# A change to a kernel

A Trainium2 kernel in Tile. Each change is traced through the code before it is run; then its result is given, and at the end why.

## The inputs

From the reference program:

~~~python
D_MODEL = 1024
BATCH = 1
SEQ = 2048
DEPTH = 2
GRID_W = 64
CTX_LEN = 256
N_MIXERS = 3
NORM_EPS = 1e-6
A_WIDTH = 2 * D_MODEL
A_CHUNK = 128
A_GROUPS = 8
B_WIDTH = 2 * D_MODEL
B_WINDOWS = (2, 4, 8, 16)
B_GROUP_W = B_WIDTH // len(B_WINDOWS)
C_HEAD_DIM = 64
C_Q_HEADS = D_MODEL // C_HEAD_DIM
C_KV_HEADS = C_Q_HEADS // 4
C_GROUP = C_Q_HEADS // C_KV_HEADS
C_QW = C_Q_HEADS * C_HEAD_DIM
C_KVW = C_KV_HEADS * C_HEAD_DIM
C_WINDOW = 128
C_BLOCK = 128
ROPE_THETA = 10000.0
kernel_name = 'hybrid_gmlp_pool_swa_prefix_dit'
_first_inputs = setup_inputs
_narrow_inputs = setup_inputs
~~~

The reference program's inputs, by name, type and shape:

~~~text
x: float32 [1, 2048, 1024]
c: float32 [1, 1024]
ctx: float32 [1, 256, 1024]
c_ctx: float32 [1024]
ada_w: float32 [2, 1024, 3072]
ada_b: float32 [2, 3072]
norm_g: float32 [2, 1024]
final_g: float32 [1024]
gmlp_w_in: float32 [1, 1024, 6144]
gmlp_vnorm_g: float32 [1, 2048]
gmlp_vnorm_b: float32 [1, 2048]
gmlp_w_s: float32 [1, 8, 128, 128]
gmlp_b_s: float32 [1, 8, 128]
gmlp_w_out: float32 [1, 2048, 1024]
pool_w_in: float32 [1, 1024, 4096]
pool_w_grp: float32 [1, 4, 512, 512]
pool_scale: float32 [1, 2048]
pool_w_out: float32 [1, 2048, 1024]
attn_w_in: float32 [0, 1024, 2560]
attn_sink: float32 [0, 16]
attn_w_out: float32 [0, 1024, 1024]
~~~

## The kernel

This version passes the check below.

~~~python
from collections import deque
from contextlib import ExitStack
from functools import partial
import numpy as np
import concourse.bass as bass
import concourse.tile as tile
from concourse import mybir
from concourse.masks import make_identity
from concourse._compat import with_exitstack
F32 = mybir.dt.float32
F32R = mybir.dt.float32r
AF = mybir.ActivationFunctionType
ALU = mybir.AluOpType
P = 128
D = 1024
L = 2048
KD = D // P
NC = 16
TB = 512
W2 = 2 * TB
WIN = (2, 4, 8, 16)
EPS = 1e-6
SMALL = (("c", KD), ("ada_b0", 24), ("ada_b1", 24), ("norm_g0", KD), ("norm_g1", KD),
         ("vn_g", NC), ("vn_b", NC), ("pool_scale", NC), ("final_g", KD))
NPAIR = 10
LAST = ((W2 - 8, 388), (W2 + 380, 388), (W2 + 768, 256))
class Stream:
    LEAD = 4
    def __init__(self):
        self.jobs, self.ready, self.loaded, self.made, self.ahead = [], {}, 0, 0, 3
    def add(self, *jobs):
        self.jobs.extend(jobs)
        return list(range(len(self.jobs) - len(jobs), len(self.jobs)))
    def make(self, n=1):
        for _ in range(n):
            while self.loaded < min(len(self.jobs), self.made + 1 + self.LEAD):
                load = self.jobs[self.loaded][0]
                if load is not None:
                    load()
                self.loaded += 1
            if self.made < len(self.jobs):
                self.ready[self.made] = self.jobs[self.made][1]()
                self.made += 1
    def get(self, i):
        self.make(max(0, i + self.ahead + 1 - self.made))
        return self.ready[i]
@with_exitstack
def hybrid_kernel(ctx: ExitStack, tc: tile.TileContext, a: dict):
    nc = tc.nc
    cst = ctx.enter_context(tc.tile_pool(name="cst", bufs=1))
    big = ctx.enter_context(tc.tile_pool(name="big", bufs=1))
    pair_pool = ctx.enter_context(tc.tile_pool(name="pair", bufs=NPAIR))
    raw_pool = ctx.enter_context(tc.tile_pool(name="raw", bufs=4))
    sp = ctx.enter_context(tc.tile_pool(name="sp", bufs=2))
    ps = ctx.enter_context(tc.tile_pool(name="ps", bufs=8, space=bass.MemoryType.PSUM))
    dram = ctx.enter_context(tc.tile_pool(name="dram", bufs=1, space=bass.MemoryType.DRAM))
    wf_d = dram.tile([8, 2, P, 2, 4, P], F32, name="wf_d")
    t_d = dram.tile([2, 8, 2, P, W2], F32, name="t_d")
    x1_d = dram.tile([KD, P, L], F32, name="x1_d")
    x2_d = dram.tile([KD, P, W2], F32, name="x2_d")
    s_d = dram.tile([NC, P, L], F32, name="s_d")
    y_d = dram.tile([NC, P, L], F32, name="y_d")
    mx_d = dram.tile([NC, P, L], F32, name="mx_d")
    gs_d = dram.tile([NC, P, L], F32, name="gs_d")
    hs_d = dram.tile([4, 4, P, TB], F32, name="hs_d")
    bt_d = dram.tile([P, L], F32, name="bt_d")
    BIG = {"A": 6, "V": 4, "Q": 2, "X": 2}
    def bigtile(tag, dtype=F32R, name="big"):
        return big.tile([P, W2 * 2], dtype, name=name, tag=tag, bufs=BIG[tag])
    wk = None
    WK = {}
    def work(tag, width=512):
        return wk.tile([P, WK[tag][0]], F32, name=tag, tag=tag, bufs=WK[tag][1])[:, 0:width]
    def bank(name="ps"):
        return ps.tile([P, 512], F32, name=name, tag="ps")
    def part(pair, *idx):
        return tuple(t[idx] for t in pair)
    every = slice(None)
    def mm3(out, w, x, first, last):
        nc.tensor.matmul(out, w[0], x[0], start=first, stop=False)
        nc.tensor.matmul(out, w[0], x[1], start=False, stop=False)
        nc.tensor.matmul(out, w[1], x[0], start=False, stop=last)
    def put(pair, src):
        nc.scalar.copy(pair[0], src)
        nc.vector.tensor_sub(pair[1], src, pair[0].bitcast(F32))
    side = deque()
    def do_side(n=1000):
        for _ in range(min(n, len(side))):
            side.popleft()()
    st = Stream()
    def st_load(dst, src):
        st.last = nc.sync.dma_start(dst, src).ins
    def load(dst, src):
        with tc.issue_after(st.last):
            nc.sync.dma_start(dst, src)
    def new_pair():
        return (pair_pool.tile([P, 512], F32R, name="whi", tag="whi"),
                pair_pool.tile([P, 512], F32R, name="wlo", tag="wlo"))
    def raw_tile():
        return raw_pool.tile([P, W2], F32, name="raw", tag="raw")
    def split(src):
        p = new_pair()
        put(p, src)
        return p
    def half_jobs(src, step=W2):
        box = []
        def load():
            box.append(raw_tile())
            for o in range(0, W2, step):
                st_load(box[0][:, o:o + step], src()[:, o:o + step])
        return (load, lambda: split(box[0][:, 0:512])), (None, lambda: split(box[0][:, 512:W2]))
    def halves(src, step=W2):
        return st.add(*half_jobs(src, step))
    ORDER = (1, 2, 4, 6, 7, 5, 3)
    def unit_jobs(q):
        m = {}
        def load():
            r1, r2 = r = [raw_tile(), raw_tile()]
            for kh in range(2):
                st_load(r[kh], q(kh))
            m["b"] = r1[:, 0:512], r1[:, 512:W2], r2[:, 0:512], r2[:, 512:W2]
        def j1():
            return split(m["b"][0])
        def j2():
            return split(m["b"][2])
        def j4():
            b11, b12, b21, b22 = m["b"]
            nc.vector.tensor_sub(b11, b12, b11)
            m["t2"] = work("t2")
            nc.vector.tensor_sub(m["t2"], b22, b11)
            nc.vector.tensor_sub(b21, b21, m["t2"])
            return split(b21)
        def j7():
            b11, b12, b21, b22 = m["b"]
            nc.vector.tensor_sub(b12, b22, b12)
            return split(b12)
        return [(load, j1), (None, j2), (None, j4), (None, lambda: split(m["t2"])), (None, j7),
                (None, lambda: split(m["b"][0])), (None, lambda: split(m["b"][3]))]
    def unit_jobs_made(m, c, q):
        src = ((q, 0, 0), (q, 1, 0), (t_d, 1, 0), (t_d, 1, 1), (t_d, 0, 1), (t_d, 0, 0), (q, 1, 1))
        jobs, box = [], []
        for i, (t, kh, nh) in enumerate(src):
            o = (i % 2) * 512
            def load(i=i, o=o, t=t, kh=kh, nh=nh):
                if i % 2 == 0:
                    box.append(raw_tile())
                src = t_d[m, c, kh] if t is t_d else q(kh)
                st_load(box[-1][:, o:o + 512], src[:, nh * 512:nh * 512 + 512])
            jobs.append((load, lambda i=i, o=o: split(box[i // 2][:, o:o + 512])))
        return jobs
    def two_units(u, g, mixed):
        n = 3 if mixed else len(ORDER)
        i = st.add(*u[:n], *g[:n], *u[n:], *g[n:])
        m = len(ORDER) + n
        return dict(zip(ORDER, i[:n] + i[2 * n:m])), dict(zip(ORDER, i[n:2 * n] + i[m:]))
    def wf(c, kh):
        return wf_d[c, kh].rearrange("p h k n -> p (h k n)")
    def half_job(src):
        box = []
        def load():
            box.append(raw_tile()[:, 0:512])
            st_load(box[0], src())
        return st.add((load, lambda: split(box[0])))[0]
    def fusion_jobs(g):
        rhs, lhs = [], [[], []]
        for kh in range(2):
            for cc in range(4):
                if kh == 0 and cc % 2 == 0:
                    rhs += halves(lambda cc=cc: a["pool_grp"][g, cc // 2], 512 if g == 0 and cc == 0 else W2)
                lhs[kh].append(half_job(lambda kh=kh, cc=cc: a["pool_wpT"][g, cc, :, kh * 512:kh * 512 + 512]))
        return rhs, lhs
    def v_jobs():
        return [[j for i in range(4) for j in halves(lambda n=n, i=i: a["g_wv"][n, i])] for n in range(4)]
    def ug_jobs():
        return [two_units(unit_jobs(lambda kh, c=c: a["g_wu"][c, kh]), unit_jobs(lambda kh, c=c: a["g_wg"][c, kh]), c == 0)
                for c in range(8)]
    def y0_job(c, b):
        box = []
        def load():
            box.append(work("s"))
            st_load(box[0], y_d[c, :, b * TB:(b + 1) * TB])
        return load, lambda: split(box[0])
    def c_jobs(y, w):
        jobs = []
        for c in range(0, NC, 2):
            h = [half_jobs(lambda c=c: w[c]) for c in (c, c + 1)]
            i = st.add(y(c), h[0][0], y(c + 1), h[1][0], h[0][1], h[1][1])
            jobs.append(((i[0], i[2]), (i[1], i[3]), (i[4], i[5])))
        return jobs
    def c0_jobs(b):
        return c_jobs(lambda c: y0_job(c, b), a["g_wo"])
    def y1_job(c, t0, n, pair):
        box = []
        def load():
            for src in (mx_d, gs_d):
                box.append(work("g", n))
                st_load(box[-1], src[c, :, t0:t0 + n])
        def make():
            mx, gs = box
            nc.vector.scalar_tensor_tensor(mx, mx, psc[:, c:c + 1], gs, ALU.mult, ALU.mult)
            p = pair()
            put(p, mx)
            return p
        return load, make
    def c1_jobs(t0, n):
        return c_jobs(lambda c: y1_job(c, t0, n, lambda: part(new_pair(), every, slice(0, n))), a["p_wo"])
    def c2_jobs(t0, n):
        held = []
        def y(c):
            def pair():
                if c % 4 == 0:
                    tag = ("V", "V", "Q", "X")[c // 4]
                    held.append((bigtile(tag), bigtile(tag)))
                return part(held[c // 4], every, slice((c % 4) * 512, (c % 4) * 512 + n))
            return st.add(y1_job(c, t0, n, pair))
        def w(c, h):
            return [half_job(lambda: a["p_wo"][c][:, h * 512:h * 512 + 512])]
        ys, ws = [], [[], []]
        for c in range(NC):
            ys += y(c)
            ws[0] += w(c, 0)
        for c in range(NC):
            ws[1] += w(c, 1)
        return ys, ws
    jf = [fusion_jobs(g) for g in range(4)]
    jv = [v_jobs() for _ in range(2)]
    jug = [ug_jobs()]
    jc0 = [c0_jobs(0)]
    jv += [v_jobs() for _ in range(2)]
    jc0.append(c0_jobs(1))
    jug.append(ug_jobs())
    jc0 += [c0_jobs(2), c0_jobs(3)]
    def pg_jobs():
        return [two_units(unit_jobs_made(0, c, partial(wf, c)),
                          unit_jobs_made(1, c, lambda kh, c=c: a["p_wg"][c, kh]), False) for c in range(8)]
    FIRST = ((0, 508), (508, 508))
    jpg = [pg_jobs()]
    jc1 = [c1_jobs(*s) for s in FIRST]
    jpg.append(pg_jobs())
    jc2 = [c2_jobs(*s) for s in LAST]
    l0_stack = ExitStack()
    wk = l0_stack.enter_context(tc.tile_pool(name="wk0", bufs=1))
    WK.update(g=(512, 9), s=(512, 4), th=(512, 2), t2=(512, 2), ra=(512, 1), x=(512, 3))
    st.ahead = 4
    st.get(0)
    smalls = cst.tile([P, sum(w for _, w in SMALL)], F32, name="smalls")
    nc.gpsimd.dma_start(smalls, a["smalls"])
    small, o = {}, 0
    for name, w in SMALL:
        small[name] = smalls[:, o:o + w]
        o += w
    c_sb, vg, vb, psc, fg = (small[n] for n in ("c", "vn_g", "vn_b", "pool_scale", "final_g"))
    ada_b = [small[f"ada_b{i}"] for i in range(2)]
    norm_g = [small[f"norm_g{i}"] for i in range(2)]
    ident = cst.tile([P, P], F32, name="ident")
    make_identity(nc, ident)
    ones = cst.tile([P, P], F32, name="ones")
    nc.gpsimd.memset(ones, 1.0)
    nhalf = cst.tile([P, 4], F32, name="nhalf")
    nc.gpsimd.memset(nhalf, -0.5)
    for t in (vg, vb, psc):
        nc.gpsimd.tensor_scalar_mul(t, t, 0.5)
    warm = bank("warm")
    for i in range(10):
        nc.tensor.matmul(warm[:, 0:P], ones, ones, start=True, stop=True)
    th8 = cst.tile([P, KD], F32, name="th8")
    nc.scalar.activation(th8, c_sb, AF.Tanh, scale=0.5)
    cond = cst.tile([P, KD], F32, name="cond")
    nc.vector.scalar_tensor_tensor(cond, th8, 1.0, c_sb, ALU.add, ALU.mult)
    nc.vector.tensor_scalar_mul(cond, cond, 0.5)
    mod = [cst.tile([P, 24], F32, name=f"mod{i}") for i in range(2)]
    acol = [cst.tile([P, KD], F32, name=f"acol{i}") for i in range(2)]
    def ahead(n, fetch, places=2):
        got = []
        def get(i):
            while len(got) < min(n, i + 1 + places):
                got.append(fetch(len(got)))
            return got[i]
        return get
    def ada_steps(i, g0, ng, raw, acc_tile):
        box = []
        cols = slice(g0 * P, (g0 + ng) * P)
        def fetch(k):
            r = raw()[:, 0:ng * P]
            load(r, a["ada_w"][i, k, :, cols])
            return r
        row = ahead(KD, fetch)
        def step(k):
            if k == 0:
                box.append(acc_tile())
            acc = box[0][:, 0:ng * P]
            r = row(k)
            if k == 0:
                nc.vector.tensor_scalar_mul(acc, r, cond[:, 0:1])
            else:
                nc.vector.scalar_tensor_tensor(acc, r, cond[:, k:k + 1], acc, ALU.mult, ALU.add)
        def last():
            acc = box[0]
            pm = bank("pm")
            for m in range(ng):
                nc.tensor.matmul(pm[:, m:m + 1], acc[:, m * P:(m + 1) * P], ones[:, 0:1], start=True, stop=True)
            s = slice(g0, g0 + ng)
            nc.vector.tensor_add(mod[i][:, s], pm[:, 0:ng], ada_b[i][:, s])
            if g0 < 16 <= g0 + ng:
                nc.vector.scalar_tensor_tensor(acol[i], mod[i][:, KD:2 * KD], 1.0, norm_g[i], ALU.add, ALU.mult)
        return [partial(row, 0)] + [partial(step, k) for k in range(KD)] + [last]
    def ada_late(i, *gs):
        return [f for g in gs for f in ada_steps(i, g, 4, lambda: work("x"), lambda: work("ra"))]
    def rsqrt(out, v, tmp):
        pw, cols = v.shape
        power = nc.gpsimd.tensor_tensor(out, v, nhalf[:pw, 0:cols], ALU.pow).ins
        nc.vector.tensor_mul(tmp, out, out)
        nc.vector.tensor_mul(tmp, tmp, v)
        nc.vector.tensor_scalar(tmp, tmp, -0.5, 1.5, ALU.mult, ALU.add)
        nc.vector.tensor_mul(out, out, tmp)
        return power
    class Rms:
        def __init__(self, n, acc, sq):
            self.n, self.acc_tag, self.sq_tag = n, acc, sq
        def square(self, x, first):
            n = self.n
            if first:
                self.acc = work(self.acc_tag, n)
                nc.scalar.activation(self.acc, x, AF.Square)
            else:
                sq = work(self.sq_tag, n)
                nc.scalar.activation(sq, x, AF.Square)
                nc.vector.tensor_add(self.acc, self.acc, sq)
        def root(self):
            n = self.n
            nt = (n + P - 1) // P
            pc = bank("pss")
            for t in range(nt):
                w = min(P, n - t * P)
                nc.tensor.matmul(pc[:w, t:t + 1], self.acc[:, t * P:t * P + w], ones[:, 0:1], start=True, stop=True)
            msq = sp.tile([P, 4], F32, name="msq")
            self.r = sp.tile([P, 4], F32, name="r0")
            tmp = sp.tile([P, 4], F32, name="r1")
            for lo_t, hi_t, w in ((0, n // P, P), (n // P, nt, n % P)):
                if hi_t > lo_t:
                    s = slice(lo_t, hi_t)
                    nc.vector.tensor_scalar(msq[:w, s], pc[:w, s], 1.0 / D, EPS, ALU.mult, ALU.add)
                    self.pow = rsqrt(self.r[:w, s], msq[:w, s], tmp[:w, s])
        def diagonals(self):
            n = self.n
            self.dg = []
            for o in range(0, n, P):
                w = min(P, n - o)
                dg = self.acc[:w, o:o + w]
                nc.vector.tensor_scalar_mul(dg, ident[:w, :w], self.r[:w, o // P:o // P + 1])
                self.dg.append(dg)
        def spread(self, keep=False):
            n = self.n
            pr = bank("pr")
            for t, dg in enumerate(self.dg):
                w = min(P, n - t * P)
                nc.tensor.matmul(pr[:, t * P:t * P + w], ones[:w, :], dg, start=True, stop=True)
            if keep:
                self.out = pr[:, 0:n]
                return
            self.out = sp.tile([P, 512], F32, name="rrow", tag="rrow", bufs=2)[:, 0:n]
            nc.scalar.copy(self.out, pr[:, 0:n])
        def steps(self, row):
            def step(d):
                self.square(row(d), d == 0)
            return [partial(step, d) for d in range(KD)] + [self.root, self.diagonals, self.spread]
    def src0(b):
        return lambda d: a["xT"][d, :, b * TB:(b + 1) * TB]
    def src1(b):
        return lambda d: x1_d[d, :, b * TB:(b + 1) * TB]
    def fetched_rms(src, n, acc, sq, wait=0):
        rms = Rms(n, acc, sq)
        def fetch(d):
            x = work(sq, n)
            load(x, src(d))
            return x
        row = ahead(KD, fetch)
        def step(d):
            x = row(d)
            if d == 0:
                rms.square(x, True)
            else:
                nc.scalar.activation(x, x, AF.Square)
                nc.vector.tensor_add(rms.acc, rms.acc, x)
        pause = [lambda: None] * wait
        return rms, ([partial(row, 0)] + [partial(step, d) for d in range(KD)] + pause
                     + [rms.root] + pause + [rms.diagonals] + pause + [rms.spread])
    QN = {"A11": ("A", 0), "A12": ("A", 0), "A22": ("A", 0), "A21": ("Q", 0),
          "S1": ("V", 0), "S3": ("V", 0), "S2": ("Q", 0), "S4": ("X", 0)}
    class Rows:
        def __init__(self, i, src, rms):
            self.i, self.src, self.rms, self.q = i, src, rms, {}
        def quarter(self, name, k):
            if name not in self.q:
                tag = QN[name][0]
                self.q[name] = (bigtile(tag, name=name), bigtile(tag, name=name))
            return part(self.q[name], every, slice(k * 512, k * 512 + 512))
        def fetch(self, half, d, tile_of):
            x = tile_of()
            load(x, self.src[half](d))
            return x
        def modulate(self, half, d, x):
            i = self.i
            nc.vector.tensor_mul(x, x, self.rms[half].out)
            nc.scalar.activation(x, x, AF.Identity, bias=mod[i][:, d:d + 1], scale=acol[i][:, d:d + 1])
        def half_steps(self, half, rows=None):
            row = rows.__getitem__ if rows is not None else ahead(KD, lambda d: self.fetch(half, d, lambda: work("g")))
            def step(d):
                x = row(d)
                self.modulate(half, d, x)
                put(self.quarter(f"A{half + 1}{d // 4 + 1}", d % 4), x)
            return [partial(row, 0)] + [partial(step, d) for d in range(KD)]
        def sum_steps(self, tile_of, quarters=()):
            xs = {}
            def fetch(k):
                if quarters:
                    xs[k] = [self.fetch(h, kh * 4 + k, tile_of) for h in range(2) for kh in range(2)]
            def mods(k):
                if not quarters:
                    xs[k] = []
                    for name in ("A11", "A12", "A21", "A22"):
                        hi, lo = self.quarter(name, k)
                        xs[k].append(tile_of())
                        nc.vector.tensor_add(xs[k][-1], hi.bitcast(F32), lo.bitcast(F32))
                    return
                if k < 3:
                    fetch(k + 1)
                for j, x in enumerate(xs[k]):
                    self.modulate(j // 2, (j % 2) * 4 + k, x)
            def one(k):
                h11, h12, h21, h22 = xs[k]
                for name, x in (("A11", h11), ("A12", h12), ("A22", h22)):
                    if name in quarters:
                        put(self.quarter(name, k), x)
                s = h22
                nc.vector.tensor_add(s, h21, h22)
                put(self.quarter("S1", k), s)
            def two(k):
                h11, h12, h21, s = xs[k]
                nc.vector.tensor_sub(s, s, h11)
                put(self.quarter("S2", k), s)
                nc.vector.tensor_sub(h21, h11, h21)
                put(self.quarter("S3", k), h21)
            def three(k):
                h11, h12, h21, s = xs[k]
                nc.vector.tensor_sub(h12, h12, s)
                put(self.quarter("S4", k), h12)
            return [partial(fetch, 0)] + [partial(f, k) for k in range(4) for f in (mods, one, two, three)]
        def early_sums(self):
            def make(k):
                x = []
                for name in ("A11", "A12", "A21", "A22"):
                    hi, lo = self.quarter(name, k)
                    x.append(work("g"))
                    nc.vector.tensor_add(x[-1], hi.bitcast(F32), lo.bitcast(F32))
                h11, h12, h21, h22 = x
                nc.vector.tensor_add(h22, h21, h22)
                nc.vector.tensor_sub(h21, h11, h21)
                nc.vector.tensor_sub(h11, h22, h11)
                nc.vector.tensor_sub(h12, h12, h11)
                for j, t in enumerate((h11, h21, h22, h12)):
                    nc.gpsimd.dma_start(hs_d[j, k], t)
            names = [(name, j, k) for j, name in enumerate(("S2", "S3", "S1", "S4")) for k in range(4)]
            def fetch(i):
                x = work("x")
                load(x, hs_d[names[i][1], names[i][2]])
                return x
            row = ahead(len(names), fetch)
            def take(i):
                x = row(i)
                put(self.quarter(names[i][0], names[i][2]), x)
            return [partial(make, k) for k in range(4)], [partial(row, 0)] + [partial(take, i) for i in range(len(names))]
        def operand(self, name):
            return [self.quarter(name, k) for k in range(4)]
    NAME = {1: "A11", 6: "S2", 2: "A12", 7: "S3", 4: "A22", 5: "S1", 3: "S4"}
    def unit(rows, idx, dest, done):
        o11, o12, o21, o22 = dest
        held = []
        def step(pn, pace=1):
            w = st.get(idx[pn])
            x = rows.operand(NAME[pn])
            b = bank("pu")
            for k in range(4):
                mm3(b, part(w, every, slice(k * P, (k + 1) * P)), x[k], k == 0, k == 3)
            if pn == 1:
                nc.scalar.copy(o12, b)
            elif pn == 2:
                nc.vector.tensor_add(o11, o12, b)
                done(0)
            elif pn == 4:
                held.append(b)
            elif pn == 6:
                nc.vector.tensor_add(o12, o12, b)
            elif pn == 7:
                nc.vector.tensor_add(o22, o12, b)
                nc.vector.tensor_add(o21, o22, held[0])
                done(2)
            elif pn == 5:
                nc.vector.tensor_add(o22, o22, b)
                nc.vector.tensor_add(o12, o12, b)
                done(3)
            else:
                nc.vector.tensor_add(o12, o12, b)
                done(1)
            do_side(pace)
        return step
    def fuse(g):
        rhs, lhs = jf[g]
        stores = []
        for kh in range(2):
            pf = [bank("pf") for _ in range(4)]
            for cc in range(4):
                x = st.get(rhs[cc])
                w = st.get(lhs[kh][cc])
                for k in range(4):
                    mm3(pf[k], part(w, every, slice(k * P, (k + 1) * P)), x, cc == 0, cc == 3)
                do_side(1 if g < 3 else 5)
            t = bigtile("QAVV"[g], F32, "fst")
            for kk in range(4):
                dst = t[:, kk * 512:kk * 512 + 512]
                nc.scalar.copy(dst, pf[kk])
                stores.append(partial(
                    nc.gpsimd.dma_start,
                    wf_d[(g % 2) * 4:(g % 2) * 4 + 4, kh, :, g // 2, kk, :].rearrange("j p n -> p j n"),
                    dst.rearrange("p (j n) -> p j n", j=4)))
        return stores
    def sum_quarters(m, c, q):
        box = []
        def fetch():
            for kh in range(2):
                for o in (0, 512):
                    box.append(work("g"))
                    load(box[-1], q(kh)[:, o:o + 512])
        def sums():
            b11, b12, b21, b22 = box
            nc.vector.tensor_sub(b11, b12, b11)
            nc.vector.tensor_sub(b12, b22, b12)
            nc.vector.tensor_sub(b22, b22, b11)
            nc.vector.tensor_sub(b21, b21, b22)
            for j in range(4):
                nc.gpsimd.dma_start(t_d[m, c, j // 2, :, (j % 2) * 512:(j % 2) * 512 + 512], box[j])
        return [fetch, sums]
    def paired(jobs):
        f = [g for t in jobs for g in t]
        return f[:1] + [g for i in range(1, len(f) - 1, 2) for g in (f[i + 1], f[i])] + f[-1:]
    xb = []
    def row_start(d):
        if d == len(xb):
            xb.append(work("g"))
            load(xb[d], src0(0)(d))
        return xb[d]
    rms0 = [Rms(TB, "ra", "x")]
    ada = ada_steps(0, 0, 16, lambda: bigtile("V", F32, "araw"), lambda: bigtile("X", F32, "aacc"))
    rs = rms0[0].steps(row_start)
    rows = Rows(0, [src0(0), src0(1)], rms0)
    rest = lambda: None
    side.extend([ada[0], rs[0], rs[1], ada[1], rs[2], rest, ada[2], rs[3], rs[4], ada[3], rs[5], rest, ada[4], rs[6], rs[7], rest, ada[5],
                 rest, ada[6], rs[8], rest, ada[7], rs[9], rest, ada[8], rs[10], ada[9]] + rows.half_steps(0, xb))
    def late(f):
        with tc.issue_after(rms0[0].pow):
            f()
    for g in range(4):
        stores = fuse(g)
        side.extend(partial(late, f) for f in stores)
    do_side()
    def spatial_steps(first):
        box = []
        def fetch():
            box.extend((bigtile("X", F32, "bt"), bigtile("X", F32, "wsT")[:, 0:W2]))
            load(box[1], a["w_sT"])
            if not first:
                load(box[0], bt_d)
        def make():
            bt, wsT = box
            bsb = raw_tile()
            load(bsb, a["b_s"].broadcast_to([P, 8 * P]))
            nc.gpsimd.tensor_scalar_mul(bsb, bsb, 0.5)
            for q in range(2):
                pw = bank("pw")
                nc.tensor.matmul(pw, ones, wsT[:, q * 512:q * 512 + 512], start=True, stop=True)
                for g in range(4 * q, 4 * q + 4):
                    for c in (2 * g, 2 * g + 1):
                        nc.vector.scalar_tensor_tensor(
                            bt[:, c * P:(c + 1) * P], pw[:, (g % 4) * P:(g % 4 + 1) * P], vb[:, c:c + 1],
                            bsb[:, g * P:(g + 1) * P], ALU.mult, ALU.add)
            nc.gpsimd.dma_start(bt_d, bt)
        return box, [fetch, make] if first else [fetch]
    def a_phase(b, rows, sgu):
        st.ahead = 2
        half = b % 2
        h = rows.operand(f"A{half + 1}1") + rows.operand(f"A{half + 1}2")
        v = [bigtile("V", F32, "v") for _ in range(4)]
        bst = [sp.tile([P, 4, 6], F32, name="bst", tag="bst", bufs=4) for _ in range(4)]
        pace = (len(side) + 13) // 14
        for n in range(4):
            for t in range(4):
                pv = bank("pv")
                for k in range(KD):
                    w = st.get(jv[b][n][k])
                    mm3(pv, part(h[k], every, slice(t * P, (t + 1) * P)), w, k == 0, k == KD - 1)
                    if t == 3 and k < 6 and n < 3:
                        st.make()
                nc.scalar.activation(v[t][:, n * 512:(n + 1) * 512], pv, AF.Gelu_apprx_tanh)
                nc.vector.bn_stats(bst[t][:, n, :], v[t][:, n * 512:(n + 1) * 512])
                if n == 3:
                    mv = sp.tile([P, 2], F32, name="mv", tag="mv", bufs=2)
                    nc.vector.bn_aggr(mv, bst[t].rearrange("p a b -> p (a b)"))
                    ve = sp.tile([P, 1], F32, name="ve", tag="ve", bufs=2)
                    nc.vector.tensor_scalar_add(ve, mv[:, 1:2], EPS)
                    rs = sp.tile([P, 1], F32, name="rs", tag="rs", bufs=2)
                    rt = sp.tile([P, 1], F32, name="rt", tag="rt", bufs=2)
                    rsqrt(rs, ve, rt)
                    sh = sp.tile([P, 1], F32, name="sh", tag="sh", bufs=2)
                    nc.vector.tensor_scalar(sh, mv[:, 0:1], rs, -1.0, ALU.mult, ALU.mult)
                    nc.vector.tensor_scalar(v[t][:, 0:W2], v[t][:, 0:W2], mv[:, 0:1], rs, ALU.subtract, ALU.mult)
                    nc.scalar.activation(v[t][:, W2:2 * W2], v[t][:, W2:2 * W2], AF.Identity, bias=sh, scale=rs)
                do_side(pace)
        do_side()
        bt, wsT = sgu
        for c0 in (0, 8):
            pb = [bank("psp") for _ in range(8)]
            for ts in ((0, 1, 2), (3,)):
                for i, p in enumerate(pb):
                    c = c0 + i
                    for t in ts:
                        nc.tensor.matmul(p[:, t * P:(t + 1) * P], v[t][:, c * P:(c + 1) * P],
                                         wsT[:, (c // 2) * P:(c // 2 + 1) * P], start=True, stop=True)
                    if ts[0] == 3:
                        s = work("g")
                        nc.vector.scalar_tensor_tensor(
                            s.rearrange("p (t m) -> p t m", t=4), p.rearrange("p (t m) -> p t m", t=4), vg[:, c:c + 1],
                            bt[:, c * P:(c + 1) * P].rearrange("p (o m) -> p o m", o=1).broadcast_to([P, 4, P]),
                            ALU.mult, ALU.add)
                        eng = nc.gpsimd if i % 2 else nc.scalar
                        eng.dma_start(s_d[c, :, b * TB:(b + 1) * TB], s)
    def b_phase0(bb, rows, pace):
        st.ahead = 4
        pos = lambda c, j: (c + 8 * (j % 2), bb * W2 + (j // 2) * TB)
        for c in range(8):
            gu = [work("g") for _ in range(4)]
            u = unit(rows, jug[bb][c][0], gu, lambda j: nc.scalar.activation(gu[j], gu[j], AF.Gelu_apprx_tanh))
            if c > 0:
                for pn in ORDER:
                    u(pn)
            gt = [work("g") for _ in range(4)]
            ss = {}
            for j in (0, 2, 3, 1):
                cc, t0 = pos(c, j)
                ss[j] = work("s")
                load(ss[j], s_d[cc, :, t0:t0 + TB])
            def gate(j):
                cc, t0 = pos(c, j)
                s, th = ss[j], work("th")
                nc.scalar.activation(th, gt[j], AF.Tanh, scale=0.5)
                nc.vector.scalar_tensor_tensor(th, th, 1.0, gt[j], ALU.add, ALU.mult)
                nc.vector.tensor_mul(s, s, gu[j])
                nc.vector.tensor_mul(s, s, th)
                nc.gpsimd.dma_start(y_d[cc, :, t0:t0 + TB], s)
            g = unit(rows, jug[bb][c][1], gt, gate)
            if c > 0:
                for pn in ORDER:
                    g(pn)
                continue
            for pns, n in ((ORDER[:3], pace), (ORDER[3:], 1)):
                for f in (u, g):
                    for pn in pns:
                        f(pn, n)
        do_side()
    def residual(d, x, po, gate, turns=True):
        g = gate[:, 16 + d:17 + d]
        if d % 2 == 0 or not turns:
            nc.vector.scalar_tensor_tensor(x, po, g, x, ALU.mult, ALU.add)
        else:
            t = work("th", x.shape[1])
            nc.scalar.activation(t, po, AF.Copy, scale=g)
            nc.vector.tensor_add(x, x, t)
    def c_phase(jobs, t0, n, x_src, gate, tag, store):
        st.ahead = 4
        po = []
        pace = (len(side) + NC - 5) // (NC - 4)
        def fetch(d):
            x = work("x" if d % 5 < 3 else tag, n)
            load(x, x_src[d, :, t0:t0 + n])
            return x
        row = ahead(KD, fetch, 4)
        for c2, (iy, *iw) in enumerate(jobs):
            for d in range(KD):
                if c2 == 0:
                    po.append(bank("po"))
                for j in range(2):
                    w, y = st.get(iw[d // 4][j]), st.get(iy[j])
                    mm3(po[d][:, 0:n], part(w, every, slice((d % 4) * P, (d % 4 + 1) * P)), y,
                        c2 + j == 0, c2 + j == NC // 2)
                if d % 4 == 3:
                    do_side(pace)
            if c2 == NC // 2 - 2:
                row(0)
        for d in range(KD):
            x = row(d)
            residual(d, x, po[d][:, 0:n], gate)
            nc.gpsimd.dma_start(store[d, :, t0:t0 + n], x)
    def c_phase0(b):
        c_phase(jc0[b], b * TB, TB, a["xT"], mod[0], "s", x1_d)
    tsum = [sum_quarters(1, c, lambda kh, c=c: a["p_wg"][c, kh]) for c in range(8)]
    tsum += [sum_quarters(0, c, partial(wf, c)) for c in range(8)]
    sgu, spatial = spatial_steps(True)
    rms, steps = fetched_rms(src0(1), TB, "ra", "x", 3)
    rms0.append(rms)
    side.extend(spatial[:1] + steps + rows.half_steps(1) + spatial[1:])
    do_side(2)
    a_phase(0, rows, sgu)
    early, sums = rows.early_sums()
    side.extend(early + ada_late(0, 16, 20))
    a_phase(1, rows, sgu)
    rms0 = []
    for b in (2, 3):
        rms, steps = fetched_rms(src0(b), TB, "ra", "x", 5)
        rms0.append(rms)
        side.extend(steps)
    side.extend(ada_late(1, 0, 4, 8))
    side.extendleft(reversed(sums))
    b_phase0(0, rows, 3)
    rows = Rows(0, [src0(2), src0(3)], rms0)
    side.extend(rows.half_steps(0) + paired(tsum[0:3]))
    c_phase0(0)
    sgu, spatial = spatial_steps(False)
    side.extend(spatial + rows.half_steps(1) + paired(tsum[3:6]))
    do_side(2)
    a_phase(2, rows, sgu)
    side.extend(paired(tsum[6:10]))
    a_phase(3, rows, sgu)
    side.extend(rows.sum_steps(lambda: work("g")) + paired(tsum[10:12]))
    c_phase0(1)
    rms1 = []
    for b in (0, 1):
        rms, steps = fetched_rms(src1(b), TB, "ra", "x", 8)
        rms1.append(rms)
        side.extend(steps)
    side.extend(ada_late(1, 12, 16, 20))
    b_phase0(1, rows, 1)
    side.extend(paired(tsum[12:16]))
    c_phase0(2)
    rows = Rows(1, [src1(0), src1(1)], rms1)
    side.extend(rows.sum_steps(lambda: work("g"), ("A11", "A12", "A22")))
    c_phase0(3)
    do_side()
    l0_stack.close()
    wk = ctx.enter_context(tc.tile_pool(name="wk1", bufs=1))
    WK.update(pc=(1048, 3), sw=(1048, 2), g=(512, 6), th=(512, 1), ra=(512, 1), x=(512, 3))
    keep = cst.tile([P, NC, 16], F32, name="keep")
    edge_l = cst.tile([P, 4, 8], F32, name="edge_l")
    edge_r = cst.tile([P, 4, 8], F32, name="edge_r")
    for i, w in enumerate(WIN):
        for t in range(w // 2):
            nc.gpsimd.memset(edge_l[:, i, t:t + 1], w / (t + w // 2))
        for t in range(w // 2 - 1):
            nc.gpsimd.memset(edge_r[:, i, t:t + 1], w / (w - 1 - t))
    def pool_steps(bb, c, pc):
        lo, no = (16, W2 - 8) if bb == 0 else (8, W2 + 8)
        gi = c // 4
        win = WIN[gi]
        box = [pc, 1, lo - win // 2 + 1, lo + no + win // 2 - 1]
        steps = []
        def add():
            cur, width, a0, a1 = box
            dst = work("sw", 1048)
            if width == 1:
                nc.vector.tensor_add(dst[:, a0:a1], cur[:, a0 - 1:a1 - 1], cur[:, a0:a1])
            else:
                hh = width // 2
                a0, a1 = a0 + hh, a1 - hh
                nc.vector.tensor_add(dst[:, a0:a1], cur[:, a0 - hh:a1 - hh], cur[:, a0 + hh:a1 + hh])
            box[:] = [dst, 2 * width, a0, a1]
        def last():
            cur = box[0]
            if bb == 0:
                nc.vector.tensor_mul(cur[:, lo:lo + win // 2], cur[:, lo:lo + win // 2], edge_l[:, gi, :win // 2])
            elif win > 2:
                e, m = lo + no, win // 2 - 1
                nc.vector.tensor_mul(cur[:, e - m:e], cur[:, e - m:e], edge_r[:, gi, :m])
            mx = cur[:, lo:lo + no]
            nc.vector.scalar_tensor_tensor(mx, mx, 1.0 / win, pc[:, lo:lo + no], ALU.mult, ALU.subtract)
            t0 = 0 if bb == 0 else W2 - 8
            nc.gpsimd.dma_start(mx_d[c, :, t0:t0 + no], mx)
        w = 1
        while w < win:
            steps.append(add)
            w *= 2
        return steps + [last]
    def b_phase1(bb, rows):
        st.ahead = 4
        for c in range(8):
            pcs = [work("pc", 1048) for _ in range(2)]
            for pc, cc in zip(pcs, (c, c + 8)):
                if bb == 0:
                    nc.gpsimd.memset(pc[:, 0:16], 0.0)
                else:
                    nc.gpsimd.tensor_copy(pc[:, 0:16], keep[:, cc, :])
                    nc.gpsimd.memset(pc[:, 1040:1048], 0.0)
            dest = [pcs[j % 2][:, 16 + (j // 2) * TB:16 + (j // 2) * TB + TB] for j in range(4)]
            def pooled(j):
                if j == 1 or j == 2:
                    i = j % 2
                    cc = c + 8 * i
                    if bb == 0:
                        nc.gpsimd.tensor_copy(keep[:, cc, :], pcs[i][:, 1024:1040])
                    side.extendleft(reversed(pool_steps(bb, cc, pcs[i])))
            u = unit(rows, jpg[bb][c][0], dest, pooled)
            for pn in ORDER:
                u(pn)
            gt = [work("g") for _ in range(4)]
            def gate(j):
                cc, t0 = c + 8 * (j % 2), bb * W2 + (j // 2) * TB
                th = work("th")
                nc.scalar.activation(th, gt[j], AF.Tanh, scale=0.5)
                nc.vector.scalar_tensor_tensor(gt[j], th, 1.0, gt[j], ALU.add, ALU.mult)
                nc.gpsimd.dma_start(gs_d[cc, :, t0:t0 + TB], gt[j])
            g = unit(rows, jpg[bb][c][1], gt, gate)
            for pn in ORDER:
                g(pn, 2)
        do_side()
    def final_out(rms, x, d, t0, n, eng):
        nc.vector.scalar_tensor_tensor(x, x, fg[:, d:d + 1], rms.out, ALU.mult, ALU.mult)
        eng.dma_start(a["out"][d, :, t0:t0 + n], x)
    b_phase1_side = []
    rms1 = []
    for b in (2, 3):
        rms, steps = fetched_rms(src1(b), TB, "ra", "x", 8)
        rms1.append(rms)
        b_phase1_side += steps
    side.extend(b_phase1_side)
    b_phase1(0, rows)
    rows = Rows(1, [src1(2), src1(3)], rms1)
    wide = []
    def half_wide():
        if not wide:
            t = work("pc", 1048)
            wide.extend((t[:, 524:524 + 512], t[:, 0:512]))
        return wide.pop()
    sums = rows.sum_steps(half_wide, ("A11", "A12", "A22"))
    side.extend(sums[:8])
    c_phase(jc1[0], *FIRST[0], x1_d, mod[1], "g", x2_d)
    side.extend(sums[8:])
    c_phase(jc1[1], *FIRST[1], x1_d, mod[1], "g", x2_d)
    def final_steps(t0, n):
        src = lambda d: x2_d[d, :, t0:t0 + n]
        rms, steps = fetched_rms(src, n, "ra", "x", 5)
        def fetch(d):
            x = work("x", n)
            load(x, src(d))
            return x
        row = ahead(KD, fetch)
        return steps + [(lambda d=d: final_out(rms, row(d), d, t0, n, nc.gpsimd)) for d in range(KD)]
    for s in FIRST:
        side.extend(final_steps(*s))
    b_phase1(1, rows)
    st.ahead = 4
    for j, (t0, n) in enumerate(LAST):
        iy, iw = jc2[j]
        tiles = [work(tag, 1048) for tag in ("pc", "pc", "pc", "sw")]
        xt = [tiles[d // 2][:, (d % 2) * n:(d % 2) * n + n] for d in range(KD)]
        rms = Rms(n, "ra", "x")
        last = j == len(LAST) - 1
        for dh in range(2):
            for d in range(4 * dh, 4 * dh + 4):
                nc.scalar.dma_start(xt[d], x1_d[d, :, t0:t0 + n])
            po = [bank("po") for _ in range(4)]
            for c in range(0, NC, 2):
                for i in range(4):
                    for cc in (c, c + 1):
                        mm3(po[i][:, 0:n], part(st.get(iw[dh][cc]), every, slice(i * P, (i + 1) * P)), st.get(iy[cc]),
                            cc == 0, cc == NC - 1)
                    if i % 2:
                        do_side(1)
            for i in range(4):
                d = 4 * dh + i
                residual(d, xt[d], po[i][:, 0:n], mod[1], not last)
                rms.square(xt[d], d == 0)
        do_side()
        engs = (nc.sync, nc.scalar) if last else (nc.gpsimd, nc.gpsimd)
        pause = [] if last else [lambda: None] * 3
        side.extend(pause + [rms.root] + pause + [rms.diagonals] + pause + [partial(rms.spread, last)]
                    + [partial(final_out, rms, xt[d], d, t0, n, engs[d % 2]) for d in range(KD)])
    do_side()
def _layouts(i):
    def cols(v):
        return v.reshape(-1, P).T
    w = i["gmlp_w_in"][0]
    pw = i["pool_w_in"][0]
    def quarters(m):
        return m.reshape(2, 4, P, 2, 8, P).transpose(4, 0, 2, 3, 1, 5).reshape(8, 2, P, W2)
    r = {
        "xT": i["x"][0].T.reshape(KD, P, L),
        "ada_w": i["ada_w"].reshape(2, KD, P, 3 * D),
        "g_wu": quarters(w[:, 0:2048]),
        "g_wv": w[:, 2048:4096].reshape(4, 2, P, 4, 512).transpose(3, 0, 2, 1, 4).reshape(4, 4, P, W2),
        "g_wg": quarters(w[:, 4096:6144]),
        "g_wo": i["gmlp_w_out"][0].reshape(NC, P, D),
        "w_sT": i["gmlp_w_s"][0].transpose(2, 0, 1).reshape(P, 8 * P),
        "b_s": i["gmlp_b_s"][0].reshape(1, 8 * P),
        "pool_wpT": pw[:, 0:2048].T.reshape(4, 4, P, W2),
        "pool_grp": i["pool_w_grp"][0].reshape(4, 2, 2, P, 512).transpose(0, 1, 3, 2, 4).reshape(4, 2, P, W2),
        "p_wg": quarters(pw[:, 2048:4096]),
        "p_wo": i["pool_w_out"][0].reshape(NC, P, D),
    }
    s = {"c": i["c"][0], "vn_g": i["gmlp_vnorm_g"][0], "vn_b": i["gmlp_vnorm_b"][0],
         "pool_scale": i["pool_scale"][0], "final_g": i["final_g"]}
    for j in range(2):
        s[f"ada_b{j}"], s[f"norm_g{j}"] = i["ada_b"][j], i["norm_g"][j]
    r["smalls"] = np.concatenate([cols(s[name]) for name, _ in SMALL], axis=1)
    return r
def kernel(**inputs):
    import numpy as _np
    import concourse.bacc as _bacc
    import concourse.tile as _tile
    from concourse import mybir as _mybir
    from concourse.bass_utils import run_bass_kernel_spmd as _run
    nc = _bacc.Bacc("TRN2", target_bir_lowering=False, num_devices=1, dynamic_dma_scratch_size=4096)
    arrays, aps = {}, {}
    for name, v in _layouts({k: _np.asarray(v) for k, v in inputs.items()}).items():
        v = _np.ascontiguousarray(v)
        arrays[f"in_{name}"] = v
        aps[name] = nc.dram_tensor(f"in_{name}", v.shape, _mybir.dt.from_np(v.dtype), kind="ExternalInput").ap()
    aps["out"] = nc.dram_tensor("out_0", (KD, P, L), F32, kind="ExternalOutput").ap()
    with _tile.TileContext(nc) as tc:
        hybrid_kernel(tc, aps)
    r = _run(nc, [arrays], core_ids=[0])
    out = r.results[0]["out_0"]
    return _np.ascontiguousarray(out.reshape(D, L).T)[None]
~~~

## The check

Each version is built for the chip and then run in the instruction-level simulator with its race detector on. The run must end, and the outputs must be finite and agree with the reference within bounds. A version can fail by a data race, a semaphore race, a deadlock, NaN or inf, wrong values, a read of memory that it has not written, or a refusal by the build. The simulator fills memory that was never written with NaN and refuses most reads of bytes that still belong to an earlier tile. Tile gives a tile its slot at its first write; tiles of one tag take their slots in the order in which the code first writes them, while other ready work may be reordered; a deadlock over slots is found when the kernel is built.

## Change 1, to the kernel above

~~~diff
--- before.py
+++ after.py
@@ -76,10 +76,10 @@
     def part(pair, *idx):
         return tuple(t[idx] for t in pair)
     every = slice(None)
-    def mm3(out, w, x, first, last):
-        nc.tensor.matmul(out, w[0], x[0], start=first, stop=False)
-        nc.tensor.matmul(out, w[0], x[1], start=False, stop=False)
-        nc.tensor.matmul(out, w[1], x[0], start=False, stop=last)
+    def mm3(out, w, x, first, last, onto=False):
+        nc.tensor.matmul(out, w[0], x[0], start=first and not onto, stop=False, skip_group_check=onto)
+        nc.tensor.matmul(out, w[0], x[1], start=False, stop=False, skip_group_check=onto)
+        nc.tensor.matmul(out, w[1], x[0], start=False, stop=last, skip_group_check=onto)
     def put(pair, src):
         nc.scalar.copy(pair[0], src)
         nc.vector.tensor_sub(pair[1], src, pair[0].bitcast(F32))
@@ -111,7 +111,7 @@
         return (load, lambda: split(box[0][:, 0:512])), (None, lambda: split(box[0][:, 512:W2]))
     def halves(src, step=W2):
         return st.add(*half_jobs(src, step))
-    ORDER = (1, 2, 4, 6, 7, 5, 3)
+    ORDER = (1, 2, 6, 5, 7, 3, 4)
     def unit_jobs(q):
         m = {}
         def load():
@@ -123,21 +123,21 @@
             return split(m["b"][0])
         def j2():
             return split(m["b"][2])
-        def j4():
+        def j6():
             b11, b12, b21, b22 = m["b"]
             nc.vector.tensor_sub(b11, b12, b11)
-            m["t2"] = work("t2")
-            nc.vector.tensor_sub(m["t2"], b22, b11)
-            nc.vector.tensor_sub(b21, b21, m["t2"])
-            return split(b21)
+            t2 = work("t2")
+            nc.vector.tensor_sub(t2, b22, b11)
+            nc.vector.tensor_sub(b21, b21, t2)
+            return split(t2)
         def j7():
             b11, b12, b21, b22 = m["b"]
             nc.vector.tensor_sub(b12, b22, b12)
             return split(b12)
-        return [(load, j1), (None, j2), (None, j4), (None, lambda: split(m["t2"])), (None, j7),
-                (None, lambda: split(m["b"][0])), (None, lambda: split(m["b"][3]))]
+        return [(load, j1), (None, j2), (None, j6), (None, lambda: split(m["b"][0])), (None, j7),
+                (None, lambda: split(m["b"][3])), (None, lambda: split(m["b"][2]))]
     def unit_jobs_made(m, c, q):
-        src = ((q, 0, 0), (q, 1, 0), (t_d, 1, 0), (t_d, 1, 1), (t_d, 0, 1), (t_d, 0, 0), (q, 1, 1))
+        src = ((q, 0, 0), (q, 1, 0), (t_d, 1, 1), (t_d, 0, 0), (t_d, 0, 1), (q, 1, 1), (t_d, 1, 0))
         jobs, box = [], []
         for i, (t, kh, nh) in enumerate(src):
             o = (i % 2) * 512
@@ -149,7 +149,7 @@
             jobs.append((load, lambda i=i, o=o: split(box[i // 2][:, o:o + 512])))
         return jobs
     def two_units(u, g, mixed):
-        n = 3 if mixed else len(ORDER)
+        n = 2 if mixed else len(ORDER)
         i = st.add(*u[:n], *g[:n], *u[n:], *g[n:])
         m = len(ORDER) + n
         return dict(zip(ORDER, i[:n] + i[2 * n:m])), dict(zip(ORDER, i[n:2 * n] + i[m:]))
@@ -458,9 +458,9 @@
                 nc.vector.tensor_sub(h21, h11, h21)
                 nc.vector.tensor_sub(h11, h22, h11)
                 nc.vector.tensor_sub(h12, h12, h11)
-                for j, t in enumerate((h11, h21, h22, h12)):
+                for j, t in enumerate((h11, h22, h21, h12)):
                     nc.gpsimd.dma_start(hs_d[j, k], t)
-            names = [(name, j, k) for j, name in enumerate(("S2", "S3", "S1", "S4")) for k in range(4)]
+            names = [(name, j, k) for j, name in enumerate(("S2", "S1", "S3", "S4")) for k in range(4)]
             def fetch(i):
                 x = work("x")
                 load(x, hs_d[names[i][1], names[i][2]])
@@ -474,34 +474,33 @@
             return [self.quarter(name, k) for k in range(4)]
     NAME = {1: "A11", 6: "S2", 2: "A12", 7: "S3", 4: "A22", 5: "S1", 3: "S4"}
     def unit(rows, idx, dest, done):
-        o11, o12, o21, o22 = dest
-        held = []
+        o11, o12, _, o22 = dest
+        banks = {}
+        home = {1: "u", 6: "u", 7: "u", 4: "u", 2: "v", 5: "w", 3: "w"}
         def step(pn, pace=1):
             w = st.get(idx[pn])
             x = rows.operand(NAME[pn])
-            b = bank("pu")
+            onto = home[pn] in banks
+            b = banks.setdefault(home[pn], None if onto else bank("pu"))
             for k in range(4):
-                mm3(b, part(w, every, slice(k * P, (k + 1) * P)), x[k], k == 0, k == 3)
+                mm3(b, part(w, every, slice(k * P, (k + 1) * P)), x[k], k == 0, k == 3, onto)
             if pn == 1:
+                nc.scalar.copy(o11, b)
+            elif pn == 2:
+                nc.vector.tensor_add(o11, o11, b)
+                done(0, o11)
+            elif pn == 6:
                 nc.scalar.copy(o12, b)
-            elif pn == 2:
-                nc.vector.tensor_add(o11, o12, b)
-                done(0)
-            elif pn == 4:
-                held.append(b)
-            elif pn == 6:
+            elif pn == 5:
+                nc.scalar.copy(o22, b)
+            elif pn == 7:
+                nc.vector.tensor_add(o22, o22, b)
+                done(3, o22)
+            elif pn == 3:
                 nc.vector.tensor_add(o12, o12, b)
-            elif pn == 7:
-                nc.vector.tensor_add(o22, o12, b)
-                nc.vector.tensor_add(o21, o22, held[0])
-                done(2)
-            elif pn == 5:
-                nc.vector.tensor_add(o22, o22, b)
-                nc.vector.tensor_add(o12, o12, b)
-                done(3)
+                done(1, o12)
             else:
-                nc.vector.tensor_add(o12, o12, b)
-                done(1)
+                done(2, b)
             do_side(pace)
         return step
     def fuse(g):
@@ -638,21 +637,21 @@
         pos = lambda c, j: (c + 8 * (j % 2), bb * W2 + (j // 2) * TB)
         for c in range(8):
             gu = [work("g") for _ in range(4)]
-            u = unit(rows, jug[bb][c][0], gu, lambda j: nc.scalar.activation(gu[j], gu[j], AF.Gelu_apprx_tanh))
+            u = unit(rows, jug[bb][c][0], gu, lambda j, o: nc.scalar.activation(gu[j], o, AF.Gelu_apprx_tanh))
             if c > 0:
                 for pn in ORDER:
                     u(pn)
             gt = [work("g") for _ in range(4)]
             ss = {}
-            for j in (0, 2, 3, 1):
+            for j in (0, 3, 1, 2):
                 cc, t0 = pos(c, j)
                 ss[j] = work("s")
                 load(ss[j], s_d[cc, :, t0:t0 + TB])
-            def gate(j):
+            def gate(j, o):
                 cc, t0 = pos(c, j)
                 s, th = ss[j], work("th")
-                nc.scalar.activation(th, gt[j], AF.Tanh, scale=0.5)
-                nc.vector.scalar_tensor_tensor(th, th, 1.0, gt[j], ALU.add, ALU.mult)
+                nc.scalar.activation(th, o, AF.Tanh, scale=0.5)
+                nc.vector.scalar_tensor_tensor(th, th, 1.0, o, ALU.add, ALU.mult)
                 nc.vector.tensor_mul(s, s, gu[j])
                 nc.vector.tensor_mul(s, s, th)
                 nc.gpsimd.dma_start(y_d[cc, :, t0:t0 + TB], s)
@@ -661,7 +660,7 @@
                 for pn in ORDER:
                     g(pn)
                 continue
-            for pns, n in ((ORDER[:3], pace), (ORDER[3:], 1)):
+            for pns, n in ((ORDER[:2], pace), (ORDER[2:], 1)):
                 for f in (u, g):
                     for pn in pns:
                         f(pn, n)
@@ -798,7 +797,9 @@
                     nc.gpsimd.tensor_copy(pc[:, 0:16], keep[:, cc, :])
                     nc.gpsimd.memset(pc[:, 1040:1048], 0.0)
             dest = [pcs[j % 2][:, 16 + (j // 2) * TB:16 + (j // 2) * TB + TB] for j in range(4)]
-            def pooled(j):
+            def pooled(j, o):
+                if j == 2:
+                    nc.scalar.copy(dest[2], o)
                 if j == 1 or j == 2:
                     i = j % 2
                     cc = c + 8 * i
@@ -809,11 +810,11 @@
             for pn in ORDER:
                 u(pn)
             gt = [work("g") for _ in range(4)]
-            def gate(j):
+            def gate(j, o):
                 cc, t0 = c + 8 * (j % 2), bb * W2 + (j // 2) * TB
                 th = work("th")
-                nc.scalar.activation(th, gt[j], AF.Tanh, scale=0.5)
-                nc.vector.scalar_tensor_tensor(gt[j], th, 1.0, gt[j], ALU.add, ALU.mult)
+                nc.scalar.activation(th, o, AF.Tanh, scale=0.5)
+                nc.vector.scalar_tensor_tensor(gt[j], th, 1.0, o, ALU.add, ALU.mult)
                 nc.gpsimd.dma_start(gs_d[cc, :, t0:t0 + TB], gt[j])
             g = unit(rows, jpg[bb][c][1], gt, gate)
             for pn in ORDER:
~~~

### Trace

1. The diff, hunk by hunk.
- `mm3` gains `onto`: with it no matmul carries `start`, and `skip_group_check=onto` is passed. Touches PSUM banks of tag `ps`.
- `ORDER` becomes `(1, 2, 6, 5, 7, 3, 4)`.
- `unit_jobs`: `j4` becomes `j6`, and the job list is permuted; raw tiles and tag `t2` (2 slots).
- `unit_jobs_made`: `src` is permuted over `t_d` and `q`.
- `two_units`: the mixed prefix `n` goes from 3 to 2.
- `early_sums`: the `hs_d` rows and the order of `names` swap S1 and S3.
- `unit`: banks `u`, `v`, `w`, accumulated across products; `done` gets a source operand.
- `b_phase0`: `gate` and the GELU read `o`; the `s` loads are reordered; the first group becomes `ORDER[:2]` at `pace`.
- `b_phase1`: `pooled` copies `dest[2]` out of PSUM, and `gate` reads `o`.

2. `mm3` and the banks. For product 1, `home` is "u" and absent, so `onto` is False and k=0 issues `start=True` over 512 columns on 128 partitions. Product 6 finds "u" present, so all 12 matmuls have `start=False`. Question: does the sum continue after `stop=True` on product 1? The Trainium skill's PSUM page says `last_mm` has no observable effect and that a matmul without `first_mm` adds where the bit is set. No other matmul with `start` targets that bank while the tile lives, so the bits stay set. Whether the builder takes `skip_group_check` is not shown; its name fits the use. The accumulation closes.

3. Algebra. The old code gives o11=p1+p2, o12=p1+p6+p5+p3, o21=p1+p6+p7+p4, o22=p1+p6+p7+p5. The new code: o11 = copy of p1, plus v=p2. At 6, u=p1+p6 goes to o12. At 5, w=p5 goes to o22. At 7, u=p1+p6+p7 and `tensor_add(o22, o22, b)` completes o22. At 3, w=p5+p3 is added to o12. At 4, u=p1+p6+p7+p4 is handed out as `b`. All four match.

4. Weight operands. `j6` forms b11=B12-B11, t2=B22-b11, b21=B21-t2 and returns `split(t2)`, which is position 3, product 6. Then `b[0]` goes to 5, `j7` to 7, `b[3]` to 3, and `b[2]` to 4, still holding B21-t2. In `unit_jobs_made`, `sum_quarters` stores b11, b12, b21, b22 at (0,0), (0,1), (1,0), (1,1). Product 6 reads (1,1), 5 reads (0,0), 7 reads (0,1), 3 reads q(1,1), 4 reads (1,0). Each is right.

5. `two_units` with n=2: the stream is u1 u2 g1 g2, then five of u, then five of g. `zip(ORDER, i[:n] + i[2*n:m])` has m=9: i[0:2]+i[4:9] for u, and i[2:4]+i[9:14] for g. Seven indices each, in use order. Indexing closes.

6. `early_sums` content. h22 becomes h21+h22 (S1), h21 becomes h11-h21 (S3), h11 becomes S2 and h12 becomes S4. The stored tuple `(h11, h22, h21, h12)` agrees with names S2, S1, S3, S4. Values are right; the moment of loading is a separate matter.

7. Question: are all S tiles written before the first unit reads them? For the first `b_phase0(0, rows, 3)` the only writers of S1..S4 are the `take` steps, placed by `side.extendleft(reversed(sums))`. `sums` has 17 entries: entry 0 is `row(0)`, entry i+1 is `take(i)`. Takes 0-3 write S2, 4-7 S1, 8-11 S3, 12-15 S4.

At c=0 the first group runs u1, u2, g1, g2, each ending in `do_side(3)`: 12 entries, so `row(0)` and takes 0-10. The old group of three ran six products, 18 entries, which covered all 17.

The second group runs at pace 1:
- u6 reads S2 (takes 0-3): written. Its side step then runs take 11.
- u5 reads S1 (4-7): written. Then take 12.
- u7 reads S3 (8-11): written, the last by take 11. Then take 13.
- u3 reads S4 for k=0..3. Only takes 12 and 13 have run, so k=0 and k=1 are written; k=2 and k=3 are not.

8. Could something else drain `side` or write S4 in between? `st.get` calls `make`, which runs stream jobs only. The `s` loads and `work` calls do not touch `side`. `ahead` in `row(i)` merely loads into `x` tiles; the write to S4 is `put(self.quarter(...), x)` inside `take`. `half_steps` writes only A quarters, and `sum_steps` is not called on this `Rows`. The pace stays `b_phase0(0, rows, 3)`, as no hunk touches it. Nothing closes it.

9. Consequence. `rows.operand("S4")` returns slices of the pair that `take(12)` created with tag "X", two buffers. `mm3(b, ..., x[2], ...)` then reads columns 1024-1535 of both hi and lo, and x[3] reads 1536-2047. In code order these reads precede takes 14 and 15, so dependency tracking orders the writes after the reads rather than before. The two X slots earlier held `bt`, `wsT` and `aacc`, so those bytes are another tile's leftovers or were never written. The simulator refuses such a read, or finds them never written. This does not depend on schedule. Take 14 follows u3 and take 15 follows u4, so g3 later does see a full S4; only u3 of c=0 is hit.

10. Does a slot deadlock precede it at build? S4's first write, take 12, needs the X slots of `bt` and `wsT`, whose last readers are in `a_phase(1)`, earlier in code. The 12 matmuls of u3 wait on nothing later. PSUM at c=0: u and g each hold u and v, then w, six at most. The 22 side steps of that c are the 17 of `sums` plus five early rms entries (row, squares), which take no bank. No cycle is seen.

11. Remaining places. The `s` loads in order (0, 3, 1, 2) match the order of `done`. In phase 0, `gt[2]` and its tag slot are never written, hence never claimed; `gu[2]` is written by the GELU from PSUM. In `gate`, `scalar_tensor_tensor` has one PSUM tensor, `o`, beside SBUF `th`, within the one-PSUM-input rule. In phase 1, `pooled(1)` reads pcs[1], whose dest[3] was finished at product 7; `pooled(2)` copies dest[2] before `keep` and the pool steps. `b_phase0(1)` and both `b_phase1` calls use `sum_steps` queued in an earlier phase ending in a drain, or inside `c_phase` whose pace covers it. These close.

12. Weighing. The algebra, weight permutation and bank accumulation hold. The one certain fault is at c=0 of the first gated phase: shortening the first group from 3 to 2 products cuts side entries before the second group from 18 to 12, and product 3 of u arrives with 15 of 17 run. It reads two quarters of S4 not yet written for that tile. The forecast is a refused read of unwritten or foreign bytes, rather than finite wrong values.

Verdict before the run: it reads memory that it has not written, or goes out of bounds (chance of passing: 4 in 100).

### Result

The version deadlocked.

~~~text
DeadlockException: Deadlock detected!
Tile pc_14852 (needed by I-14854, InstMemset from kernel.py::795) is waiting for a slot of tag 'pc' (without tag= or offset=, a tile's tag is its name) of pool 'wk1' (bufs=3); all of that tag's slots are held by pc_14531, pc_14532, pc_14851.
Tile sw_14701 (needed by I-14702, InstTensorTensor from kernel.py::771) is waiting for a slot of tag 'sw' (without tag= or offset=, a tile's tag is its name) of pool 'wk1' (bufs=2); all of that tag's slots are held by sw_14654, sw_14676.
Tile whi_15513 (needed by I-15515, InstTensorCopy from kernel.py::84) is waiting for a slot of tag 'whi' (without tag= or offset=, a tile's tag is its name) of pool 'pair' (bufs=10); all of that tag's slots are held by whi_14856, whi_14876, whi_14895, whi_15117, whi_15165, whi_15185, whi_15204, whi_15426, whi_15474, whi_15494.
Tile raw_15568 (needed by I-15569, InstDMACopy from kernel.py::92) is waiting for a slot of tag 'raw' (without tag= or offset=, a tile's tag is its name) of pool 'raw' (bufs=4); all of that tag's slots are held by raw_15424, raw_15447, raw_15492, raw_15530.
If the tiles on a line above must be live at the same time, raise bufs= for their tag or give some of them another tag.
  line 926, in kernel: with _tile.TileContext(nc) as tc:
~~~

## Trying a fix

Tag `sw` has two slots. At c=4 of `b_phase1(0, rows)`, product 3 calls `pooled(1)`; its `do_side(1)` runs the window-16 chain's first add, writing one `sw` tile. Product 4's `pooled(2)` puts the window-4 chain in front. Its first add takes the other slot (sw_14654, sw_14676), its second wants sw_14701. The older tile is freed only by the window-16 chain's second add, whose own tile comes later. The reordered `ORDER` set this off; pc_14852, whi_15513 and raw_15568 wait behind it. The chains must run whole; queuing both at `j == 2` does that without a third slot. Steps 7 to 9 of the trace also hold: product 3 reads `S4` after 15 of 17 `sums` entries. Pace 4 supplies all 17 by product 6.

~~~diff
--- before.py
+++ after.py
@@ -719,5 +719,5 @@
     side.extend(ada_late(1, 0, 4, 8))
     side.extendleft(reversed(sums))
-    b_phase0(0, rows, 3)
+    b_phase0(0, rows, 4)
     rows = Rows(0, [src0(2), src0(3)], rms0)
     side.extend(rows.half_steps(0) + paired(tsum[0:3]))
@@ -801,10 +801,9 @@
                 if j == 2:
                     nc.scalar.copy(dest[2], o)
-                if j == 1 or j == 2:
-                    i = j % 2
-                    cc = c + 8 * i
-                    if bb == 0:
-                        nc.gpsimd.tensor_copy(keep[:, cc, :], pcs[i][:, 1024:1040])
-                    side.extendleft(reversed(pool_steps(bb, cc, pcs[i])))
+                    for i in range(2):
+                        cc = c + 8 * i
+                        if bb == 0:
+                            nc.gpsimd.tensor_copy(keep[:, cc, :], pcs[i][:, 1024:1040])
+                        side.extendleft(reversed(pool_steps(bb, cc, pcs[i])))
             u = unit(rows, jpg[bb][c][0], dest, pooled)
             for pn in ORDER:
~~~

Each pool chain now runs to its `last` before the other starts, so two `sw` slots suffice. At most eight entries are queued, and product 4 plus the gate products run fifteen. Pace 4 gives 16 entries before product 6 and the 17th after it, so `S4` is full at product 3; c=0 still runs 26 entries as before. The remaining risks are a later slot wait in phase 1 and the PSUM accumulation across products, which no run has simulated yet. Chance of passing: 77 in 100.

The patched version passed the check.

The patched version passed, though not on a chip: the build orders every instruction, and the accumulation across products agrees with the reference. The patch cures both faults. That the chains must run whole is stricter than the rule: the version before the change put the window-16 chain in front of the window-4 chain's `last` and passed. What must not happen is that a half-run chain holds a slot that only a later first write of `sw` can free, while the chain put in front of it needs more slots than are left. The patch gives up the place of the `pcs[1]` steps between products 3 and 4 in code order, since both chains and both `keep` copies now come after product 4 there; ready work may still be reordered. The pace hunk was not tested alone, so the run does not prove that it was needed.

## Why change 1 failed

The deciding rule comes from the check's text: tiles of one tag are first written in code order, while other ready work may be reordered. Before the change the window-4 chain had run both its adds by product 5, leaving only `last`, which writes no new tile and could be scheduled early. For `S4` the rule is that dependencies follow code order, so a read placed before its write does not wait for it; three products at pace 3 in each unit had covered all the `take` entries.

On a chip. The build stops while the instructions are being ordered, so no program exists and nothing reaches a chip.

The trace in hindsight. Step 11 closed `b_phase1` after checking that `dest` was finished before `keep` and the pool steps, and did not ask how the two `pooled` calls interleave in `side`. Running `side` by hand through products 3 and 4 of the first unit and product 1 of the gate unit at `c` = 4, with `sw=(1048, 2)` and windows 4 and 16, would have shown the third tile. Step 10 looked for a slot cycle only around S4 and the banks of phase 0.

Steps 7 and 8 recount correctly. No run shows the S4 read, since the first build stopped and the patched version no longer has it; the outcome forecast in step 9 was not run. Step 12 erred in calling it the one certain fault.

To carry over. When a change reorders callbacks that push step chains to the front of a shared queue, replay the queue across each push at every chain length. Count the slots of the tag held by a half-run chain, and ask whether freeing one needs a later first write of the same tag.
